# A change to a kernel

A Trainium2 kernel in raw Bass. Each change is traced through the code before it is run; then its result is given, and at the end why.

## The inputs

From the reference program:

~~~python
D_MODEL = 2048
BATCH = 1
SEQ = 128
DEPTH = 1
DEC_BATCH = 1
DEC_SEQ = 512
PAST_LEN = 256
GRID_W = 64
N_HEADS = 16
Q_LORA = 512
KV_LORA = 256
D_NOPE = 128
D_ROPE = 64
D_V = 128
ROPE_FREQS = D_ROPE // 4
ROPE_BASE = 10000.0
Q_BLOCK = 128
GM_WIDTH = 2048
GM_GROUPS = 8
GM_GC = GM_WIDTH // GM_GROUPS
CHUNK = 128
N_EXPERTS = 16
D_FF_EXPERT = D_MODEL // 2
EC_FACTOR = 2
IN_SPLITS = (Q_LORA, KV_LORA, D_ROPE, GM_WIDTH, GM_WIDTH, D_MODEL, D_MODEL)
IN_WIDTH = sum(IN_SPLITS)
EPS = 1e-6
kernel_name = "hybrid_mla_gmlp_ec_diffusion_step"
_drawn_inputs = setup_inputs
def setup_inputs(seed: int = 0) -> dict:
    key = jax.random.key(seed)
    ks = jax.random.split(key, 32)
    f = jnp.float32
    nrm = lambda k, shape, s: jax.random.normal(k, shape, f) * s
    L, D, H = DEPTH, D_MODEL, N_HEADS
    return {
        'x_prompt': nrm(ks[0], (BATCH, SEQ, D), 1.0),
        'x_sample': nrm(ks[1], (DEC_BATCH, DEC_SEQ, D), 1.0),
        'c': nrm(ks[2], (DEC_BATCH, D), 1.0),
        'cache_ckv': nrm(ks[3], (DEC_BATCH, L, PAST_LEN, KV_LORA), 1.0),
        'cache_krope': nrm(ks[4], (DEC_BATCH, L, PAST_LEN, D_ROPE), 1.0),
        'c_ctx': nrm(ks[5], (D,), 1.0),
        'g_attn': 1.0 + nrm(ks[6], (L, D), 0.02),
        'g_ffn': 1.0 + nrm(ks[7], (L, D), 0.02),
        'w_ada': nrm(ks[8], (L, D, 6 * D), 0.5 * D ** -0.5),
        'b_ada': nrm(ks[9], (L, 6 * D), 0.02),
        'w_in': nrm(ks[10], (L, D, IN_WIDTH), D ** -0.5),
        'g_qa': 1.0 + nrm(ks[11], (L, Q_LORA), 0.02),
        'w_qb': nrm(ks[12], (L, Q_LORA, H * (D_NOPE + D_ROPE)), Q_LORA ** -0.5),
        'g_kv': 1.0 + nrm(ks[13], (L, KV_LORA), 0.02),
        'w_uk': nrm(ks[14], (L, KV_LORA, H, D_NOPE), KV_LORA ** -0.5),
        'w_uv': nrm(ks[15], (L, KV_LORA, H, D_V), KV_LORA ** -0.5),
        'w_o_mla': nrm(ks[16], (L, H * D_V, D), (H * D_V) ** -0.5),
        'g_sgu': 1.0 + nrm(ks[17], (L, GM_WIDTH), 0.02),
        'w_s': nrm(ks[18], (L, GM_GROUPS, CHUNK, CHUNK), CHUNK ** -0.5),
        'b_s': 1.0 + nrm(ks[19], (L, GM_GROUPS, CHUNK), 0.02),
        'w_o_gm': nrm(ks[20], (L, GM_WIDTH, D), GM_WIDTH ** -0.5),
        'w_out': nrm(ks[21], (L, D, D), D ** -0.5),
        'w_router': nrm(ks[22], (L, D, N_EXPERTS), D ** -0.5),
        'w_e1': nrm(ks[23], (L, N_EXPERTS, D, D_FF_EXPERT), D ** -0.5),
        'w_e3': nrm(ks[24], (L, N_EXPERTS, D, D_FF_EXPERT), D ** -0.5),
        'w_e2': nrm(ks[25], (L, N_EXPERTS, D_FF_EXPERT, D), D_FF_EXPERT ** -0.5),
        'g_final': 1.0 + nrm(ks[26], (D,), 0.02),
    }
def setup_inputs(seed=0):
    import zlib
    import numpy as np
    out = dict(_drawn_inputs(seed))
    spreads = {}
    factors = {'cache_ckv': 8.0,
     'cache_krope': 8.0,
     'g_attn': 2.893,
     'g_ffn': 8.0,
     'g_qa': 8.0,
     'w_qb': 2.703,
     'g_kv': 2.708,
     'w_uk': 3.105,
     'g_sgu': 8.0,
     'b_s': 8.0,
     'g_final': 2.896}
    for name, (base, spread) in spreads.items():
        noise = np.random.default_rng([zlib.crc32(name.encode()), seed]).standard_normal(out[name].shape)
        drawn = base * np.exp(spread * noise) if base else spread * noise
        out[name] = __import__('jax').numpy.asarray(drawn.astype(out[name].dtype))
    for name, factor in factors.items():
        out[name] = (out[name] * factor).astype(out[name].dtype)
    return out
~~~

## The kernel

This version passes the check below. Parts that the changes do not touch are left out, as marked.

~~~python
from contextlib import ExitStack
import numpy as np
import concourse.bass as bass
from concourse import mybir
ALU = mybir.AluOpType
ACT = mybir.ActivationFunctionType
AX = mybir.AxisListType
F32 = mybir.dt.float32
F32R = mybir.dt.float32r
U32 = mybir.dt.uint32
P = 128
D = 2048
KT = D // P
N_CTX, N_LAT = 128, 512
N_TOK = N_CTX + N_LAT
TT = N_TOK // P
# ... lines 17 to 24 left out
EXPERTS, D_FF = 16, D // 2
CAP_LAT, CAP_CTX = 2 * N_LAT // EXPERTS, 2 * N_CTX // EXPERTS
SLOTS = CAP_LAT + CAP_CTX
NC = 512
KG = 4
PIECE = KG * NC
# ... lines 31 to 41 left out
        self.hi, self.split, self.used = sem(f"{name}_hi"), sem(f"{name}_split"), sem(f"{name}_used")
# ... lines 43 to 45 left out
        self.nc, self.at = nc, at
# ... lines 47 to 72 left out
def product(pe, out, x_hi, x_lo, w_hi, w_lo, first, last):
    pe.matmul(out, x_hi, w_hi, start=first, stop=False)
    pe.matmul(out, x_hi, w_lo, start=False, stop=False)
    return pe.matmul(out, x_lo, w_hi, start=False, stop=last)
# ... lines 77 to 81 left out
def dense_piece(pe, st, n, g, wslot, W, x_hi, x_lo, acc, acc_ready, acc_free, evacuated, width=NC):
# ... lines 83 to 99 left out
def phase_front(nc, M, I, W, O):
    m = Map(nc, M.phase_at)
    hT_at = m.at
    M.hT_hi = m.new("hT_hi", [P, KT, N_TOK], F32R)
    M.hT_lo = m.new("hT_lo", [P, KT, N_TOK], F32R)
    M.hT_end = m.at
    half = 4 * (KT // 2) * N_TOK
# ... lines 107 to 115 left out
    M.qk_at = m.at
# ... lines 117 to 133 left out
    M.qaT_hi, M.qaT_lo = (m.new(f"qaT_{h}", [P, KG, N_TOK], F32R) for h in ("hi", "lo"))
    m.at = kr_at
    M.krT_hi, M.krT_lo = (m.new(f"krT_{h}", [P, N_KEY], F32R) for h in ("hi", "lo"))
# ... lines 137 to 142 left out
    M.wv_at = m.at = kr_at + 2 * 4 * N_KEY
# ... lines 144 to 159 left out
    M.hw_raw = [part.new(f"hw_raw{n}", [P, split_width(n) + (0 if n else 2 * HW_V)], F32) for n in range(2)]
    M.hw_hi, M.hw_lo = (part.new(f"hw_{h}", [P, 2, HW_K + HW_N + HW_R], F32R) for h in ("hi", "lo"))
    first = Map(nc, M.phase_at)
    M.third_v = [first.new(f"v_{h}2", [P, KEYT, D_V], F32R) for h in ("hi", "lo")]
    M.ckvT_hi, M.ckvT_lo = (first.new(f"ckvT_{h}", [P, 2, N_KEY], F32R) for h in ("hi", "lo"))
    M.rope_table = Map(nc, W.hi_at + 8 * PIECE).new("rope_cols_sb", [P, 2, N_TOK], F32)
    M.hw_in, M.kv_in, M.tab_in = [M.pool_sem("hw_in0"), M.pool_sem("hw_in1")], M.pool_sem("kv_in"), M.pool_sem("tab_in")
    N_CH = 2 + 4 * D // NC
# ... lines 168 to 174 left out
    with ExitStack() as ctx:
# ... lines 176 to 190 left out
        st_sem = [M.pool_sem(f"in_store{t}") for t in range(TT)]
        b_in, mod_out = M.pool_sem("i_b_in"), M.pool_sem("i_mod_out")
        consts, consts2, past_in = M.pool_sem("qk_consts"), M.pool_sem("gm_consts"), M.pool_sem("past_in")
        ctx_out, gv_in, back_in = M.pool_sem("ctx_out"), M.pool_sem("gv_in"), M.pool_sem("qk_back_in")
        q_out, kv_out = [M.pool_sem(f"q_out{b}") for b in range(3)], [M.pool_sem(f"kv_out{b}") for b in range(2)]
        g_out = [M.pool_sem(f"gm_out{t}") for t in range(TT)]
        M.front_stored = [(st_sem[t], 16 * n_stores(N_CH)) for t in range(TT)] + [(mod_out, 64 * BLOCKS)]
# ... lines 198 to 213 left out
        def _(sp):
# ... lines 215 to 218 left out
            def load_ada(n):
                if n >= 4:
                    sp.wait_ge(a_used, n - 3)
                sp.dma_start(W.stage[:, n % 4, :], I["w_ada1"][n // A1, n % A1]).then_inc(a_in[n % 4], 16)
# ... lines 223 to 228 left out
            def load_ada2(n):
# ... lines 230 to 233 left out
                sp.dma_start(W.stage[:, n % 2, :], I["w_ada2"][n // KT, n % KT]).then_inc(b_landed[n % 2], 16)
# ... lines 235 to 261 left out
        def _(pool):
            pool.memset(M.ident[:], 0.0).then_inc(ident0, 1)
# ... lines 264 to 355 left out
        def _(act):
# ... lines 357 to 368 left out
            def rows(g):
# ... lines 370 to 644 left out
        def _(pe):
# ... lines 646 to 707 left out
            def k_turn(t):
# ... lines 709 to 716 left out
                pe.transpose(ps[6 + t % 2][:, 2 * P:3 * P], kr[:, t, :], M.ident[:]).then_inc(k_tr, 1)
# ... lines 718 to 787 left out
def phase_heads(nc, M, I, W):
# ... lines 789 to 797 left out
    m.at = W.hi_at + 8 * PIECE + 4 * 2 * N_TOK
# ... lines 799 to 801 left out
    M.x_raw_at = M.phase_at + 4 * (2 * KT + KG) * N_TOK
    M.x_raw = Map(nc, M.x_raw_at).new("xT_raw", [P, 2, KG, N_TOK], F32)
    M.proj_w_in, M.proj_x_in = [M.pool_sem(f"proj_w_in{b}") for b in range(4)], [M.pool_sem(f"proj_x_in{b}") for b in range(2)]
    M.x_hi, M.x_lo = (Map(nc, M.phase_at + 4 * h * KT * N_TOK).new(f"xT_{name}", [P, KT, N_TOK], F32R) for h, name in enumerate(("hi", "lo")))
    M.first_w_lo = Map(nc, M.phase_at + 4 * 2 * KT * N_TOK).new("w_first_lo", [P, PIECE], F32R)
# ... lines 807 to 821 left out
    with ExitStack() as ctx:
        sem = phase_semaphores(ctx, nc, M)
        pair = [ctx.enter_context(nc.psum_tensor(f"h_ps{b}", [P, 2, NC], F32)) for b in range(4)]
# ... lines 825 to 830 left out
        o_out, tab_in = [M.pool_sem("o_out0"), M.pool_sem("o_out1")], M.tab_in
        first_x_hi, first_w_hi = sem("first_x_hi"), sem("first_w_hi")
        M.o_out = o_out
# ... lines 834 to 850 left out
        def v_halves(n, h):
            first = n - n % 2
# ... lines 853 to 855 left out
        def own(n):
# ... lines 857 to 861 left out
        def cols(u):
            return slice(2 * (u % 2), 2 * (u % 2) + 1)
        @block.sync
        def _(sp):
# ... lines 866 to 871 left out
            for a in range(HEADS):
# ... lines 873 to 878 left out
                if a == HEADS - 2:
                    sp.wait_ge(pv, HEADS)
                    sp.dma_start(W.stage[:, 0, :], I["w_o_gm"][0, 0]).then_inc(M.proj_w_in[0], 16)
                    for n in range(1, KG):
                        sp.dma_start(W.stage[:, n, :], I["w_o_gm"][0, n]).then_inc(M.proj_w_in[n], 16)
# ... lines 884 to 890 left out
        def _(act):
# ... lines 892 to 906 left out
            def evac_qr(n):
                act.wait_ge(rot_sum, 2 * (n // 2) + 2)
                act.activation(qr[n % 2][own(n), :], rot[n // 2 % 2][own(n), :], ACT.Copy).then_inc(e_hi, 1)
# ... lines 910 to 918 left out
            def exp(a, u):
# ... lines 920 to 922 left out
                act.activation(prob[u % 2][:].rearrange("p (c n) -> p c n", c=2), lat_scores(a, u), ACT.Exp, bias=red[:, 1, cols(u)],
                               scale=SM_SCALE, accum_out=red[:, 2, cols(u)]).then_inc(exp_ok, 1)
# ... lines 925 to 992 left out
            act.activation(W.hi[:, 0, :], W.stage[:, 0, :], ACT.Copy).then_inc(first_w_hi, 1)
            evac_o(LAST)
        @block.vector
        def _(dve):
            lo = lambda out, src, hi: dve.tensor_tensor(out, src, hi.bitcast(F32), ALU.subtract)
# ... lines 998 to 1022 left out
            def evac_qr(n):
                dve.wait_ge(e_hi, 4 * n + 2 if n else 3)
                lo(qr[n % 2][own(n + 1), :], rot[n // 2 % 2][own(n), :], qr[n % 2][own(n), :]).then_inc(e_lo, 1)
# ... lines 1026 to 1035 left out
            def top(a, u):
# ... lines 1037 to 1040 left out
                dve.tensor_reduce(red[:, 0, cols(u)], lat_scores(a, u), AX.XY, ALU.max).then_inc(mx_ok, 1)
# ... lines 1042 to 1044 left out
            def divide(a, u):
# ... lines 1046 to 1051 left out
                dve.tensor_scalar(prob[u % 2][:], prob[u % 2][:], red[:, 3, cols(u)], None, ALU.mult).then_inc(p_ok, 1)
# ... lines 1053 to 1118 left out
        def _(pe):
# ... lines 1120 to 1162 left out
            def scores(a, u):
# ... lines 1164 to 1181 left out
                rows = bass.ts(u + 1, P)
# ... lines 1183 to 1256 left out
def phase_projects(nc, M, I, W):
    m = Map(nc, M.phase_at)
    x_hi, x_lo = M.x_hi, M.x_lo
    m.at += 2 * 4 * KT * N_TOK
    side = m.new("side", [P, TT, NC], F32)
    assert m.at == M.x_raw_at
    x_raw = M.x_raw
    m.at += 4 * 2 * KG * N_TOK
    more = m.new("more", [P, TT, NC], F32)
    turned = Map(nc, W.hi_at + 8 * PIECE).new("m_turned", [P, 2, KG, P], F32)
    rows = Map(nc, W.lo_at + 8 * PIECE)
    gate, gain = rows.new("gate1", [P, 2, NC], F32), rows.new("gain2", [P, 2, NC], F32)
# ... lines 1269 to 1272 left out
    M.shift_logit = m.new("shift_logit", [P, 2, EXPERTS], F32)
    M.squares = m.new("x_squares", [P, D // NC, TT], F32)
    M.logitT = m.new("logitT", [P, N_TOK], F32)
    M.logits = m.new("logits", [P, TT * EXPERTS], F32)
    M.part_sum = m.new("part_sum", [P, EXPERTS], F32)
# ... lines 1278 to 1285 left out
    M.xg = [[wide(first_xg[:, i, t, :]) for t in range(TT)] for i in range(2)]
    M.xg.append([wide(third_xg[:, t, :] if t < 4 else more[:, t, :]) for t in range(TT)])
    M.xg.append([wide(last_xg[:, t, :]) for t in range(TT)])
    N_CH = D // NC
# ... lines 1290 to 1294 left out
    M.ew_landed = [M.pool_sem(f"ew_landed{n}") for n in range(8)]
    with ExitStack() as ctx:
# ... lines 1297 to 1302 left out
        side_in = [M.pool_sem(f"proj_side_in{t}") for t in range(TT)]
        gate_in, stored = M.pool_sem("proj_gate_in"), [M.pool_sem(f"proj_stored{t}") for t in range(TT)]
        turn_out = [M.pool_sem(f"proj_turn_out{b}") for b in range(2)]
        res, tr, tr_ev = sem("res"), sem("tr"), sem("tr_ev")
        w_r_in, shift_in, ones_ok = sem("w_router_in"), sem("shift2_in"), sem("ones_ok")
        gain_in, gain_ok, xg_ok, sq_ok = M.pool_sem("proj_gain_in"), sem("gain2_ok"), sem("xg_ok"), sem("sq_ok")
# ... lines 1309 to 1311 left out
        M.xn_stored, M.h2_stored = stored, [M.pool_sem(f"proj_h2_stored{i}") for i in range(D // NC)]
        clear_finished(nc, M)
        block = ctx.enter_context(nc.Block(no_gpsimd_drain=True))
        stage = lambda n: W.stage[:, n % 4, :]
# ... lines 1316 to 1329 left out
        def _(sp):
            def load_w(n):
                sp.wait_ge(w_split, n - 3)
                sp.dma_start(stage(n), WT[n // PER][(n % PER) // KG, n % KG]).then_inc(w_in[n % 4], 16)
# ... lines 1334 to 1346 left out
            for n in range(KG, N_PIECES):
# ... lines 1348 to 1358 left out
                    load_x(OUT, (r - PER + 5) // 4)
                if s > GM and r == 2:
                    load_x(s, 2)
                if s == MLA and r == 3:
# ... lines 1363 to 1369 stand in the diff
            def load(s, i, t):
                if s == OUT:
                    pool.dma_start(side[:, t, :], x_tile(I, t)[:, bass.ts(i, NC)]).then_inc(side_in[t], 16)
                else:
                    pool.dma_start(side[:, t, :], tile(M.acts, t, i, 3 * D if s == GM else 2 * D)).then_inc(side_in[t], 16)
                    if s == MLA:
                        pool.dma_start(more[:, t, :], tile(M.ma, t, i)).then_inc(side_in[t], 16)
# ... lines 1377 to 1380 left out
                for r in range(2):
                    pool.dma_start(gain[:, r, :], M.mod[r:r + 1, 4 * D + i * NC:4 * D + (i + 1) * NC].to_broadcast((P, NC))).then_inc(gain_in, 16)
                pool.dma_start(g_row, I["g_ffn"][:, bass.ts(i, NC)].to_broadcast((P, NC))).then_inc(gain_in, 16)
# ... lines 1384 to 1389 stand in the diff
            for t in range(TT - 1):
                load(GM, 0, t)
            pool.memset(M.part_sum[:], 0.0).then_inc(part_zero, 1)
            pool.wait_ge(part_zero, 1)
            for j in range(4):
                pool.tensor_copy(M.part_sum[32 * j:32 * j + EXPERTS, :], M.ident[32 * j:32 * j + EXPERTS, 32 * j:32 * j + EXPERTS]).then_inc(part_ok, 1)
            for c in range(3 * N_CH):
                s, i = c // N_CH, c % N_CH
                for t in range(TT):
# ... lines 1399 to 1404 left out
                    elif s != MLA:
# ... lines 1406 to 1417 left out
                for t in range(TT):
                    if c + 1 < 3 * N_CH:
# ... lines 1420 to 1425 left out
                        load((c + 1) // N_CH, (c + 1) % N_CH, t)
# ... lines 1427 to 1430 left out
        def _(act):
            def weights(n):
# ... lines 1433 to 1438 left out
                act.activation(W.hi[:, n % 2, :], stage(n), ACT.Copy).then_inc(w_h, 1)
# ... lines 1440 to 1498 left out
            act.activation(ones[:, 0:1], M.ident[:, 0:1], ACT.Sqrt)
# ... lines 1500 to 1503 left out
        def _(dve):
            sub = lambda out, src, hi: dve.tensor_tensor(out, src, hi.bitcast(F32), ALU.subtract)
            def weights(n):
                dve.wait_ge(w_h, n + 1)
                sub(W.lo[:, n % 2, :], stage(n), W.hi[:, n % 2, :]).then_inc(w_split, 1)
# ... lines 1509 to 1520 left out
            def gained(i, t):
# ... lines 1522 to 1528 left out
                dve.tensor_tensor(M.xg[i][t], wide(side[:, t, :]), wide(gain[:, min(t, 1), :]), ALU.mult).then_inc(xg_ok, 1)
# ... lines 1530 to 1615 left out
        def _(pe):
# ... lines 1617 to 1634 left out
            def turn(i, t):
# ... lines 1636 to 1644 left out
                for j in range(KG):
                    ins = pe.transpose(ps[5 + n % 2][:, bass.ts(j, P)], more[:, t, bass.ts(j, P)], M.ident[:])
                ins.then_inc(tr, 1)
            def turn_xg(i, t):
# ... lines 1649 to 1656 left out
                for j in range(KG):
                    ins = pe.transpose(out[:, bass.ts(j, P)], M.xg[i][t][:, j, :], M.ident[:])
                ins.then_inc(xg_tr, 1)
            def route(i, t):
# ... lines 1661 to 1668 left out
                for j in range(KG):
                    own = slice(32 * j, 32 * j + 32)
                    out = ps[L_BANK[t]][own, 0:P] if i == N_CH - 1 else ps[7][own, bass.ts(t - 1, P)] if t else ps[6][own, 0:P]
# ... lines 1672 to 1717 left out
def phase_experts(nc, M, I, W, O):
    PB, NP = 8, 24
    N0 = 2 * PB
    SEL = 3 * EXPERTS
    LEAD, NS, NW = 3, 8, 3
    X_END = 4 * KT * N_TOK
    m = Map(nc, M.phase_at)
    xg = m.new("xg", [SLOTS, D + 16], F32)
    xT_hi, xT_lo = (m.new(f"xgT_{h}", [P, KT, SLOTS], F32R) for h in ("hi", "lo"))
# ... lines 1727 to 1734 left out
    assert m.at <= M.phase_at + X_END
# ... lines 1736 to 1743 left out
    rows = m.new("rows", [SLOTS, EXPERTS], U32)
    cur_g = m.new("rows_gather", [SLOTS, 1], U32)
# ... lines 1746 to 1752 left out
    hT_raw = Map(nc, m.at).new("hiddenT_raw", [P, HK, SLOTS], F32)
# ... lines 1754 to 1759 left out
    own = m.new("r_from_first", [CAP_LAT, EXPERTS], F32)
    pick_f = m.new("r_picked", [CAP_LAT, EXPERTS], F32)
    mine = m.new("r_lists", [CAP_LAT, 2, SEL], F32)
    assert m.at <= M.phase_at + 2 * X_END + X_END // 4 * 3 + 4 * 4 * NC
    rows_lat, rows_ctx = m.new("rows_lat", [CAP_LAT, 1], U32), m.new("rows_ctx", [CAP_CTX, 1], U32)
    inv_rows = m.new("r_inv_rows", [P, TT, 16], F32)
    fst, rst = m.new("f_stats", [P, 5, TT], F32), m.new("last_stats", [SLOTS, 5], F32)
    assert m.at <= M.phase_at + 2 * X_END + X_END // 4 * 3 + 6144
    g_final = Map(nc, M.phase_at + 2 * X_END + X_END // 4 * 3 + 6144).new("g_final_rows", [P, D], F32)
    f_x = [[Map(nc, M.phase_at + at).new(f"f_x{b}{h}", [P, D // 2], F32) for h, at in enumerate(ats)] for b, ats in enumerate((
        (X_END, X_END + 2 * D), (2 * X_END + X_END // 4 + 4 * D, 2 * X_END + X_END // 4 + 6 * D), (2 * X_END + X_END // 4 + 8 * D, X_END + X_END // 4 + 3 * 4 * PIECE)))]
    f_x.append([Map(nc, M.phase_at + 4 * (D + 16) + h * 4 * KT * SLOTS).new(f"f_x3{h}", [P, D // 2], F32) for h in range(2)])
    f_x.append([Map(nc, M.phase_at + 4 * (D + 16) + 2 * 4 * KT * SLOTS + h * 4 * D_FF).new(f"f_x4{h}", [P, D // 2], F32) for h in range(2)])
    N_F = len(f_x)
# ... lines 1774 to 1786 stand in the diff
        sum2, var, std, inv, warm = (sem(f"r_{n}") for n in ("sum2", "var", "std", "inv", "warm"))
        log_ok, top, neg, ex, ex_inv, aff_ok, aff_tr, backs, picked, picks, pick_tr, pick_ok = (
            sem(f"r_{n}") for n in ("log_ok", "top", "neg", "ex", "ex_inv", "aff_ok", "aff_tr", "backs", "picked", "picks", "pick_tr", "pick_ok"))
        shift_in, x_sc, inv_out, issued = sem("r_shift_in"), sem("e_x_scaled"), M.pool_sem("r_inv_out"), sem("r_issued")
        f_in, f_out, g_in = [M.pool_sem(f"f_in{b}") for b in range(N_F)], [M.pool_sem(f"f_out{b}") for b in range(N_F)], sem("f_g_in")
        f_sq, f_sum, f_var, f_std, f_inv, f_ok, rows_y_ok, last_out = (
            *(sem(f"f_{n}") for n in ("sq", "sum", "var", "std", "inv", "ok", "rows")), M.pool_sem("last_out"))
        l_x, l_sq, l_sum, l_var, l_std, l_inv, l_ok, l_warm, l_half, l_raw = (sem(f"last_{n}") for n in ("x", "sq", "sum", "var", "std", "inv", "ok", "warm", "half", "raw"))
        clear_finished(nc, M)
        block = ctx.enter_context(nc.Block(no_gpsimd_drain=True))
        E13 = [I[n] for n in ("w_e1", "w_e3")]
        E2 = I["w_e2"]
        @block.sync
        def _(sp):
            def load(n, slot, src):
                load_piece(sp, s, n, slot, stage(slot), src)
            def first(e, n, j0):
                for which in range(2):
                    for q in range(PB):
                        load(n + PB * which + q, (j0 + PB * which + q) % NS, E13[which][e, q])
            def last(e, n, j0):
                for c in range(2):
# ... lines 1809 to 1814 stand in the diff
            for a, b, r in ((0, CAP_LAT, 1), (CAP_LAT, SLOTS, 0)):
                sp.dma_start(shift[a:b, :], M.mod[r:r + 1, 3 * D:4 * D].to_broadcast((b - a, D))).then_inc(shift_in, 16)
            for q in range(4, PB):
# ... lines 1818 to 1826 stand in the diff
            with sp.Fori(0, EXPERTS - 2) as i:
                first(i + 1, NP * i + N0, 0)
                last(i, NP * i + N0 + 2 * PB, 2 * PB)
            n0 = NP * (LAST - 1) + N0
            for q in range(PB):
                load(n0 + q, q, E13[0][LAST, q])
            sp.dma_start(g_final[:], I["g_final"].rearrange("(a n) -> a n", a=1).to_broadcast((P, D))).then_inc(g_in, 16)
            last(LAST - 1, n0 + PB, 0)
            for q in range(PB):
                load(n0 + 2 * PB + q, q, E13[1][LAST, q])
            last(LAST, n0 + 3 * PB, 0)
        @block.gpsimd
        def _(pool):
            pool.sem_inc(y_free, 1)
            pool.sem_inc(x_tr, 3)
            def gather(e):
                pool_wait(pool, x_tr, 3 * e + 3, passed)
                pool.wait_ge(issued, 1)
                pool.tensor_copy(cur_g[:], rows[:, bass.ds(e, 1)]).then_inc(idx_g, 1)
                pool_wait(pool, idx_g, e - 2, passed)
                pool.indirect_dma_start(out=xg[:], out_offset=None, in_=M.h2,
# ... lines 1848 to 1858 stand in the diff
                pool_wait(pool, idx_s, 2 * e + 2, passed)
            def scatter(e):
                pool_wait(pool, y_ev, 2 * e + 3, passed)
                pool.indirect_dma_start(out=M.xn, out_offset=bass.IndirectOffsetOnAxis(ap=cur_s[:, 0:1], axis=0),
# ... lines 1863 to 1873 stand in the diff
                gather(i + 3)
                scatter(i)
            for e in range(LAST - 2, LAST):
                columns_of(e)
# ... lines 1878 to 1881 left out
            pool.tensor_copy(cur_s[:], rows[:, LAST:LAST + 1]).then_inc(idx_s, 1)
# ... lines 1883 to 1885 left out
            pool.indirect_dma_start(out=xg[:, 0:D], out_offset=None, in_=M.xn,
                                    in_offset=bass.IndirectOffsetOnAxis(ap=cur_s[:, 0:1], axis=0)).then_inc(gathered, 16)
            for t in range(TT):
                if t == 3:
                    pool_wait(pool, s.used, NW + NP * (LAST - 1) + N0 + 3 * PB, passed)
# ... lines 1891 to 1901 left out
            pool.indirect_dma_start(out=O["y_prompt"][0], out_offset=bass.IndirectOffsetOnAxis(ap=rows_ctx[:, 0:1], axis=0),
                                    in_=xg[CAP_LAT:SLOTS, 0:D], in_offset=None).then_inc(last_out, 16)
            for t in range(1, TT):
                pool.wait_ge(f_out[t], 32)
            pool.indirect_dma_start(out=O["y_sample"][0], out_offset=bass.IndirectOffsetOnAxis(ap=rows_lat[:, 0:1], axis=0),
                                    in_=xg[0:CAP_LAT, 0:D], in_offset=None).then_inc(last_out, 16)
# ... lines 1908 to 1918 stand in the diff
            def hi(n, j, i):
                slot = j % NS
                uses = j // NS + 1 if i is None else N0 // NS + NP // NS * i + j // NS + 1
                w = j % NW if i is None else (N0 + j) % NW
                piece_hi(act, s, n, slot, uses, W.hi[:, w, :], stage(slot))
            def rows_hi(e, g):
                act.wait_ge(x_tr, 3 * e + g + 4)
                dst, src = turned_rows(e, g, True)
                act.activation(dst, src, ACT.Copy).then_inc(x_hi, 1)
            def silu(e):
                act.wait_ge(s.used, NW + PB if isinstance(e, int) and e == 0 else NW + N0 + NP * (e - 1) + PB)
# ... lines 1930 to 1934 left out
            def body(i, rows=True):
                n0 = NP * i + N0
                for j in range(NP):
# ... lines 1938 to 1942 left out
                    if j == 16 and rows:
                        rows_hi(i + 2, 0)
                        rows_hi(i + 2, 1)
                    if j == 20 and rows:
                        rows_hi(i + 2, 2)
            act.wait_ge(var, 1)
            act.activation(st[:, 2, :], st[:, 1, :], ACT.Sqrt).then_inc(std, 1)
            act.activation(sm[:, 2, 0:1], M.ident[:, 0:1], ACT.Exp).then_inc(warm, 1)
            act.wait_ge(warm, 1)
            act.wait_ge(neg, 1)
# ... lines 1953 to 1966 stand in the diff
                    rows_hi(1, 0)
                    rows_hi(1, 1)
                if j == PB + 5:
                    rows_hi(1, 2)
# ... lines 1971 to 1988 left out
            def l_square(h):
# ... lines 1990 to 1994 left out
                act.activation(pair[0][0:SLOTS], xg[:, bass.ts(h, D // 2)].rearrange("p (c n) -> p c n", c=2), ACT.Square,
                               accum_out=rst[:, h:h + 1]).then_inc(l_sq, 1)
            n0 = NP * (LAST - 1) + N0
            for j in range(4 * PB):
# ... lines 1999 to 2004 left out
                if j == 8:
                    act.activation(rst[:, 3:4], M.ident[0:SLOTS, 0:1], ACT.Sqrt).then_inc(l_warm, 1)
# ... lines 2007 to 2024 left out
        def _(dve):
            dve.sem_inc(s.split, NS)
            sub = lambda out, src, part: dve.tensor_tensor(out, src, part.bitcast(F32), ALU.subtract)
            def lo(n, j, i):
                slot = j % NS
                w = j % NW if i is None else (N0 + j) % NW
                piece_lo(dve, s, n, W.lo[:, w, :], stage(slot), W.hi[:, w, :])
            def rows_lo(e, g):
                dve.wait_ge(x_hi, 3 * e + g + 1)
# ... lines 2034 to 2040 stand in the diff
                dve.scalar_tensor_tensor(xg[:, c], xg[:, c], xg[:, D:D + 1], shift[:, c], ALU.mult, ALU.add).then_inc(x_sc, 1)
            def hidden(e):
                dve.wait_ge(s.used, NW + N0 if isinstance(e, int) and e == 0 else NW + N0 + NP * (e - 1) + 2 * PB)
# ... lines 2044 to 2050 left out
            def out(e, c, n_end):
                dve.wait_ge(s.used, NW + n_end)
# ... lines 2053 to 2055 left out
                half = lambda t: t[:, bass.ts(c, D // 2)].rearrange("p (c n) -> p c n", c=2)
                dve.scalar_tensor_tensor(half(y), pair[2 + c][0:SLOTS, :, :], cur_gate[:], half(gate2), ALU.mult, ALU.mult).then_inc(y_ev, 1)
            def body(i, rows=True):
                n0 = NP * i + N0
                for j in range(NP):
# ... lines 2061 to 2063 left out
                    if j in (9, 10, 11) and rows:
                        rows_scaled(i + 2, j - 9)
                    if j == 15:
                        hidden(i + 1)
                    if j == 16 and rows:
                        rows_lo(i + 2, 0)
                        rows_lo(i + 2, 1)
                    if j == 19:
                        out(i, 0, n0 + 2 * PB + 4)
                    if j == 20 and rows:
                        rows_lo(i + 2, 2)
# ... lines 2075 to 2077 left out
            half = lambda i: M.squares[:, 2 * i:2 * i + 2, :]
            dve.tensor_tensor(half(0), half(0), half(1), ALU.add).then_inc(sum2, 1)
# ... lines 2080 to 2094 left out
            dve.tensor_copy(inv_rows[:], st[:, 3, :].rearrange("p (t n) -> p t n", n=1).to_broadcast((P, TT, 16))).then_inc(inv, 1)
# ... lines 2096 to 2131 left out
            dve.tensor_tensor(own[:], mine[:, 0, lat], back_v, ALU.is_ge).then_inc(picked, 1)
            dve.scalar_tensor_tensor(pick_f[:], mine[:, 1, lat], -float(N_LAT // 2), back_i, ALU.add, ALU.subtract).then_inc(picked, 1)
            dve.tensor_copy(rows[CAP_LAT:SLOTS, :], mine[0:CAP_CTX, 1, ctx]).then_inc(pick_ok, 1)
            dve.tensor_copy(gates[CAP_LAT:SLOTS, :], mine[0:CAP_CTX, 0, ctx]).then_inc(pick_ok, 1)
            dve.wait_ge(picked, n + 4)
            dve.tensor_tensor(pick_f[:], pick_f[:], own[:], ALU.mult).then_inc(picked, 1)
            dve.wait_ge(picked, n + 5)
            dve.scalar_tensor_tensor(rows[0:CAP_LAT, :], back_i, float(N_CTX + N_LAT // 2), pick_f[:], ALU.add, ALU.add).then_inc(pick_ok, 1)
            dve.tensor_tensor(gates[0:CAP_LAT, :], mine[:, 0, lat], back_v, ALU.max).then_inc(pick_ok, 1)
            dve.scalar_tensor_tensor(rows_lat[:], pair[2][0:CAP_LAT, 1, SEL - 1:SEL], float(N_LAT // 2), pick_f[:, EXPERTS - 1:EXPERTS], ALU.add, ALU.add).then_inc(rows_y_ok, 1)
            dve.tensor_copy(rows_ctx[:], mine[0:CAP_CTX, 1, 2 * EXPERTS - 1:2 * EXPERTS]).then_inc(rows_y_ok, 1)
            dve.wait_ge(issued, 1)
# ... lines 2144 to 2156 stand in the diff
                    rows_lo(1, 0)
                    rows_lo(1, 1)
                if j == PB + 5:
                    rows_lo(1, 2)
# ... lines 2161 to 2177 left out
            def l_add(h):
                dve.wait_ge(gathered, 16 * EXPERTS + 16)
                dve.wait_ge(y_ev, 2 * LAST + 2 + h)
                c = bass.ts(h, D // 2)
                dve.tensor_tensor(xg[:, c], xg[:, c], y[:, c], ALU.add).then_inc(l_x, 1)
            def last_hidden(c):
# ... lines 2184 to 2186 left out
                else:
                    dve.wait_ge(s.used, NW + n0 + 3 * PB)
# ... lines 2189 to 2225 left out
            for h in range(2):
                c = bass.ts(h, D // 2)
                dve.scalar_tensor_tensor(xg[:, c], xg[:, c], rst[:, 4:5], g_final[0:SLOTS, c], ALU.mult, ALU.mult).then_inc(l_ok, 1)
        @block.tensor
        def _(pe):
            pe.sem_inc(s.used, NW)
            pe.sem_inc(y_ev, 1)
            def turn_rows(e, g):
                pe.wait_ge(x_sc, 3 * e + g + 1)
                first = isinstance(e, int) and e == 0
                if g == 0 and not first:
                    pe.wait_ge(sil_ok, e)
                if g == 2 and not first:
# ... lines 2239 to 2253 stand in the diff
                pe.wait_ge(y_ev, 2 * e + 1)
                for k in range(HK):
                    ins = pe.transpose(pair[3][:, k // (HK // 2), bass.ts(k % (HK // 2), SLOTS)], hid[:, bass.ts(k, P)], M.ident[0:SLOTS, 0:SLOTS])
                ins.then_inc(h_tr, 1)
            def last_up(n, w):
                pe.wait_ge(s.split, n + 1 + NS)
                for c in range(2):
                    for j in range(2):
                        k = KT - 2 + j
                        cols = slice(j * D_FF + c * NC, j * D_FF + (c + 1) * NC)
                        ins = product(pe, pair[1][0:SLOTS, c, :], xT_hi[:, k, :], xT_lo[:, k, :], W.hi[:, w, cols], W.lo[:, w, cols], False, k == KT - 1)
                    ins.then_inc(s.used if c else l_half, 1)
            def last_turn(c):
                pe.wait_ge(hid_ok, LAST + 1 + c)
                pe.wait_ge(y_ev, 2 * LAST + 1)
                for k in range(HK // 2):
                    ins = pe.transpose(pair[3][:, c, bass.ts(k, SLOTS)], hid[:, c * NC + k * P:c * NC + (k + 1) * P], M.ident[0:SLOTS, 0:SLOTS])
                ins.then_inc(h_tr, 1)
            def down(e, n, c, q, w):
# ... lines 2273 to 2275 left out
                for j in range(2):
                    k = 2 * q + j
                    for cc in range(2):
                        cols = slice(j * D // 2 + cc * NC, j * D // 2 + (cc + 1) * NC)
                        ins = product(pe, pair[2 + c][0:SLOTS, cc, :], hT_hi[:, k, :], hT_lo[:, k, :], W.hi[:, w, cols], W.lo[:, w, cols], k == 0, k == HK - 1)
                ins.then_inc(s.used, 1)
            def down_plain(c, q, j):
                pe.wait_ge(s.landed[j % NS], 16 * (N0 // NS + NP // NS * (LAST - 1) + j // NS + 1))
                for jj in range(2):
                    k = 2 * q + jj
                    for cc in range(2):
                        cols = slice(jj * D // 2 + cc * NC, jj * D // 2 + (cc + 1) * NC)
                        ins = pe.matmul(pair[2 + c][0:SLOTS, cc, :], hT_raw[:, k, :], stage(j % NS)[:, cols], start=(k == 0), stop=(k == HK - 1))
                ins.then_inc(s.used, 1)
            def body(i, turned=(xT_hi, xT_lo), rows=True):
# ... lines 2291 to 2293 left out
                for q in range(PB):
                    up(n0 + q, q, (N0 + q) % NW, pair[0], *turned)
                turn_hidden(i)
                for q in range(PB):
                    up(n0 + PB + q, q, (N0 + PB + q) % NW, pair[1], *turned)
                for c in range(2):
                    for q in range(PB // 2):
                        j = 2 * PB + 4 * c + q
                        down(i, n0 + j, c, q, (N0 + j) % NW)
                        if j == 16 and rows:
                            turn_rows(i + 2, 0)
                            turn_rows(i + 2, 1)
                        if j == 20 and rows:
                            turn_rows(i + 2, 2)
            for i in range(2):
                pe.wait_ge(aff_ok, 3)
                pe.transpose(pair[2][0:SEL, 0, bass.ts(i, P)], aff[:, i, :], M.ident[:]).then_inc(aff_tr, 1)
            pe.wait_ge(picked, 3 * (CAP_LAT // 8) - 2)
            pe.transpose(pair[3][0:CAP_LAT, 0, 0:SEL], val[:], M.ident[0:SEL, 0:SEL]).then_inc(pick_tr, 1)
            pe.wait_ge(picks, 1)
            pe.transpose(pair[3][0:CAP_LAT, 1, 0:SEL], idx_f[:], M.ident[0:SEL, 0:SEL]).then_inc(pick_tr, 1)
# ... lines 2315 to 2327 stand in the diff
                    turn_rows(1, 0)
                    turn_rows(1, 1)
                if q == 5:
                    turn_rows(1, 2)
# ... lines 2332 to 2337 left out
            for q in range(PB):
                up(n0 + q, q, (N0 + q) % NW, pair[0])
                if q == 4:
                    turn_hidden(LAST - 1)
            for c in range(2):
                for q in range(PB // 2):
                    j = PB + 4 * c + q
                    down(LAST - 1, n0 + j, c, q, (N0 + j) % NW)
            for q in range(PB - 1):
                j = 2 * PB + q
                up(n0 + j, q, (N0 + j) % NW, pair[1])
            last_up(n0 + 3 * PB - 1, (N0 + 3 * PB - 1) % NW)
            last_turn(0)
            last_turn(1)
            for c in range(2):
                for q in range(PB // 2):
# ... lines 2354 to 2358 left out
                    if j < 4 * PB - PLAIN:
                        down(LAST, n0 + j, c, q, (N0 + j) % NW)
# ... lines 2361 to 2379 left out
def build(nc, I, O, phases=99):
    outer = ExitStack()
    M, W = Names(), Names()
    M.finished = []
    M.pool_sem = lambda name: outer.enter_context(nc.semaphore(name))
    keep = Map(nc, SBUF_FROM)
    M.ident = keep.new("ident", [P, P], F32)
    M.c_st = keep.new("c_st", [P, KT, 32], F32)
    W.at = keep.at
    W.stage = keep.new("w_stage", [P, 4, PIECE], F32)
    W.hi_at = keep.at
    W.hi = keep.new("w_hi", [P, 3, PIECE], F32R)
    W.lo_at = keep.at
    W.lo = keep.new("w_lo", [P, 3, PIECE], F32R)
    M.phase_at = keep.at
    dram = lambda name, shape: nc.dram_tensor(name, shape, F32, kind="Internal").ap()
    M.mod = dram("mod", [2, 6 * D])
    M.acts = dram("acts", [N_TOK, 4 * D])
    M.oaT = dram("oaT", [D, N_TOK])
    M.ma = dram("ma", [N_TOK, D])
# ... lines 2400 to 2405 stand in the diff
    M.kvT_hi_d, M.kvT_lo_d = (rounded(f"kvT_{h}_d", [P, 3, N_KEY]) for h in ("hi", "lo"))
    todo = [lambda: phase_front(nc, M, I, W, O),
            lambda: phase_heads(nc, M, I, W),
# ... lines 2409 to 2417 left out
def laid_out(name, a):
    if name in ("w_o_mla", "w_o_gm", "w_out"):
        return pieces(a[0], NC)
    if name in ("w_e1", "w_e3"):
# ... lines 2422 to 2425 left out
def front_inputs(c, c_ctx, g_attn, w_ada, b_ada):
    w = w_ada[0].reshape(P, KT, 6 * D)
    first = w[:, :, 0:2 * D].reshape(P, A1, 2, 2, KG, 2, 2, P)
    first = first.transpose(4, 1, 0, 2, 3, 5, 6, 7).reshape(KG, A1, P, PIECE)
# ... lines 2430 to 2433 left out
    cols = np.concatenate([cs, by_tile(b[0:D]), by_tile(b[D:2 * D]), by_tile(g)], 1)
    b2 = np.zeros((4, 4, 32, NC), np.float32)
    b2[:, :, 0:2, :] = b[2 * D:].reshape(4, 4, 1, NC)
    return {"w_ada1": first, "w_ada2": rest, "front_cols": cols, "b_ada2": b2.reshape(4, P, NC)}
# ... lines 2438 to 2451 left out
def kernel(**inputs):
# ... lines 2453 to 2455 left out
    arrays, I, O = {}, {}, {}
    front = {n: np.asarray(inputs[n]) for n in ("c", "c_ctx", "g_attn", "w_ada", "b_ada")}
    mix = {n: np.asarray(inputs[n]) for n in ("cache_ckv", "cache_krope", "w_s", "b_s")}
    own = {n: np.asarray(inputs[n]) for n in ("w_qb", "w_uk", "w_uv")}
    rest = {n: a for n, a in inputs.items() if n not in own and n not in front and n not in mix and n != "w_in"}
# ... lines 2461 to 2465 left out
    for name, a in {**rest, **constants(), **front_inputs(**front), **mix_inputs(**mix), **head_weights(**own)}.items():
        a = np.ascontiguousarray(laid_out(name, np.asarray(a)))
        arrays[f"in_{name}"] = a
        I[name] = nc.dram_tensor(f"in_{name}", a.shape, mybir.dt.from_np(a.dtype), kind="ExternalInput").ap()
# ... lines 2470 to 2474 left out
~~~

## The check

Each version is built for the chip and then run in the instruction-level simulator with its race detector on. The run must end, and the outputs must be finite and agree with the reference within bounds. A version can fail by a data race, a semaphore race, a deadlock, NaN or inf, wrong values, a read of memory that it has not written, or a refusal by the build. The simulator fills memory that was never written with NaN and refuses most reads of bytes that still belong to an earlier tile.

## Change 1, to the kernel above

~~~diff
--- before.py
+++ after.py
@@ -1363,7 +1363,7 @@
                     load_x(s, 3)
             for q in range(4):
                 sp.wait_ge(w_split, N_PIECES - 3 + q)
-                sp.dma_start(W.stage[:, q, :], I["w_e1"][0, q]).then_inc(M.ew_landed[q], 16)
+                sp.dma_start(W.stage[:, q, :], I["w_e1"][0, KG + q]).then_inc(M.ew_landed[q], 16)
         @block.gpsimd
         def _(pool):
             tile = lambda ap, t, i, c0=0: ap[bass.ts(t, P), c0 + i * NC:c0 + (i + 1) * NC]
@@ -1384,6 +1384,8 @@
             def store_row(i, t):
                 pool.wait_ge(xg_ok, TT * i + t + 1)
                 pool.dma_start(M.h2[bass.ts(t, P), bass.ts(i, NC)].rearrange("p (j n) -> p j n", j=KG), M.xg[i][t]).then_inc(M.h2_stored[i], 16)
+                if i >= N_CH // 2:
+                    pool.dma_start(M.h2_back[bass.ts(t, P), bass.ts(i - N_CH // 2, NC)].rearrange("p (j n) -> p j n", j=KG), M.xg[i][t]).then_inc(M.h2_stored[i], 16)
             pool.memset(ones[:], 1.0).then_inc(ones_ok, 1)
             load(GM, 0, TT - 1)
             pool.wait_ge(w_used, 1)
@@ -1774,13 +1776,14 @@
     LAST = EXPERTS - 1
     stage = lambda slot: W.stage[:, slot, :] if slot < 4 else more_stage[slot - 4][:]
     TXG = ((0, 6), (6, 12), (12, 16))
-    TXG0 = ((0, 4), (4, 10), (10, 16))
+    TXG0 = ((8, 12), (12, 16), (0, 8))
+    FIRST = (4, 5, 6, 7, 0, 1, 2, 3)
     tiles_of = lambda e, g: (TXG0 if isinstance(e, int) and e == 0 else TXG)[g]
     with ExitStack() as ctx:
         sem = phase_semaphores(ctx, nc, M)
         pair = [ctx.enter_context(nc.psum_tensor(f"e_ps{b}", [P, 2, NC], F32)) for b in range(4)]
         s = Stream(sem, "ew", NS, NW, M.ew_landed)
-        gathered, scattered = M.pool_sem("gathered"), M.pool_sem("scattered")
+        gathered, scattered, first_half = M.pool_sem("gathered"), M.pool_sem("scattered"), M.pool_sem("first_half_gathered")
         idx_g, idx_s, passed, y_free, gate_in = sem("idx_g"), sem("idx_s"), sem("e_passed"), sem("y_free"), sem("gate2_in")
         x_tr, x_hi, x_lo, sil_ok, hid_ok, h_tr, h_hi, h_lo, y_ev = (
             sem(f"e_{n}") for n in ("x_tr", "x_hi", "x_lo", "sil_ok", "hid_ok", "h_tr", "h_hi", "h_lo", "y_ev"))
@@ -1809,6 +1812,7 @@
                     for q in range(PB // 2):
                         load(n + 4 * c + q, (j0 + 4 * c + q) % NS, E2[e, c, q])
             sp.wait_ge(inv, 2)
+            sp.dma_start(M.h2_back.rearrange("(t p) n -> p t n", p=P)[:, :, D // 2:D // 2 + 16], inv_rows[:]).then_inc(inv_out, 16)
             sp.dma_start(M.h2.rearrange("(t p) n -> p t n", p=P)[:, :, D:D + 16], inv_rows[:]).then_inc(inv_out, 16)
             for i in range(2):
                 sp.wait_ge(M.h2_stored[i], 16 * TT)
@@ -1818,9 +1822,10 @@
                 if q == PB - 1:
                     for t in range(TT):
                         sp.wait_ge(M.xn_stored[t], 16 * 2 * (D // NC))
-                load(q, q, E13[0][0, q])
+                load(q, q, E13[0][0, FIRST[q]])
             for a, b, r in ((0, CAP_LAT, 1), (CAP_LAT, SLOTS, 0)):
                 sp.dma_start(gate2[a:b, :], M.mod[r:r + 1, 5 * D:6 * D].to_broadcast((b - a, D))).then_inc(gate_in, 16)
+            sp.wait_ge(first_half, 16)
             sp.wait_ge(gathered, 16)
             for q in range(PB):
                 load(PB + q, q, E13[1][0, q])
@@ -1848,11 +1853,9 @@
                                         in_offset=bass.IndirectOffsetOnAxis(ap=cur_g[:, 0:1], axis=0)).then_inc(gathered, 16)
             def gather_first(e):
                 pool_wait(pool, x_tr, 3 * e + 3, passed)
-                pool.wait_ge(pick_ok, 4 if e else 3)
+                pool.wait_ge(pick_ok, 4)
                 pool.indirect_dma_start(out=xg[:], out_offset=None, in_=M.h2,
                                         in_offset=bass.IndirectOffsetOnAxis(ap=rows[:, e:e + 1], axis=0)).then_inc(gathered, 16)
-                if e == 0:
-                    pool.memset(cur_g[:], 0).then_inc(issued, 1)
             def columns_of(e):
                 pool.tensor_copy(cur_gate[:], gates[:, bass.ds(e, 1)]).then_inc(idx_s, 1)
                 pool.tensor_copy(cur_s[:], rows[:, bass.ds(e, 1)]).then_inc(idx_s, 1)
@@ -1863,11 +1866,16 @@
                                         in_=y[:], in_offset=None, compute_op=ALU.add).then_inc(scattered, 16)
                 pool_wait(pool, scattered, 16 * e + 16, y_free)
             for i in range(D // NC):
-                pool.wait_ge(M.h2_stored[i], 16 * TT)
-            pool.wait_ge(inv_out, 16)
+                pool.wait_ge(M.h2_stored[i], 16 * TT * (1 if i < 2 else 2))
+            pool.wait_ge(inv_out, 32)
             for t in range(TT):
                 pool.wait_ge(M.xn_stored[t], 16 * 2 * (D // NC))
-            for e in range(3):
+            pool.wait_ge(pick_ok, 3)
+            at = bass.IndirectOffsetOnAxis(ap=rows[:, 0:1], axis=0)
+            pool.indirect_dma_start(out=xg[:, D // 2:D + 16], out_offset=None, in_=M.h2_back, in_offset=at).then_inc(first_half, 16)
+            pool.memset(cur_g[:], 0).then_inc(issued, 1)
+            pool.indirect_dma_start(out=xg[:, 0:D // 2], out_offset=None, in_=M.h2[:, 0:D // 2], in_offset=at).then_inc(gathered, 16)
+            for e in range(1, 3):
                 gather_first(e)
             with pool.Fori(0, EXPERTS - 3) as i:
                 columns_of(i)
@@ -1908,11 +1916,13 @@
             pool.wait_ge(last_out, 32)
         def turn_bank(e, g):
             if isinstance(e, int) and e == 0:
-                return pair[2][:, 0, :] if g == 2 else pair[1][:, g, :]
+                return pair[2][:, :, 0:4 * SLOTS] if g == 2 else pair[1][:, g, :]
             return pair[0][:, g % 2, :]
         def turned_rows(e, g, hi):
             a, b = tiles_of(e, g)
             own = (xT2_hi, xT2_lo) if isinstance(e, int) and e == 1 else (xT_hi, xT_lo)
+            if isinstance(e, int) and e == 0 and g == 2:
+                return own[0 if hi else 1][:, a:b, :].rearrange("p (c k) n -> p c k n", c=2), turn_bank(e, g).rearrange("p c (k n) -> p c k n", n=SLOTS)
             return own[0 if hi else 1][:, a:b, :], turn_bank(e, g)[:, 0:(b - a) * SLOTS].rearrange("p (k n) -> p k n", n=SLOTS)
         @block.scalar
         def _(act):
@@ -1953,14 +1963,16 @@
             act.activation(logits[:], logits[:], ACT.Exp).then_inc(ex, 1)
             for j in range(LEAD):
                 if j == 2:
-                    act.wait_ge(M.h2_stored[2], 16 * TT)
+                    act.wait_ge(M.h2_stored[2], 32 * TT)
                 hi(j, j, None)
             act.wait_ge(picked, 3 * (CAP_LAT // 8) - 2)
             act.activation(val_r[:], val[:, ::-1], ACT.Copy).then_inc(backs, 1)
-            for g in range(3):
-                rows_hi(0, g)
+            rows_hi(0, 0)
+            rows_hi(0, 1)
             for j in range(N0):
                 hi(j + LEAD, j + LEAD, None)
+                if j == 1:
+                    rows_hi(0, 2)
                 if j == 7:
                     silu(0)
                 if j == PB + 2:
@@ -2034,7 +2046,10 @@
                 dst, src = turned_rows(e, g, False)
                 sub(dst, src, turned_rows(e, g, True)[0]).then_inc(x_lo, 1)
             def rows_scaled(e, g):
-                if g == 0:
+                first = isinstance(e, int) and e == 0
+                if first and g == 0:
+                    dve.wait_ge(first_half, 16)
+                elif g == (2 if first else 0):
                     dve.wait_ge(gathered, 16 * e + 16)
                 a, b = tiles_of(e, g)
                 c = slice(a * P, b * P)
@@ -2144,13 +2159,16 @@
             lo(0, 0, None)
             lo(1, 1, None)
             dve.wait_ge(shift_in, 32)
-            for g in range(3):
-                rows_scaled(0, g)
-            for g in range(3):
-                rows_lo(0, g)
+            rows_scaled(0, 0)
+            rows_scaled(0, 1)
+            rows_lo(0, 0)
+            rows_lo(0, 1)
             lo(2, 2, None)
+            rows_scaled(0, 2)
             for j in range(N0):
                 lo(j + LEAD, j + LEAD, None)
+                if j == 1:
+                    rows_lo(0, 2)
                 if j in (4, 5, 6):
                     rows_scaled(1, j - 4)
                 if j == PB + 2:
@@ -2239,15 +2257,16 @@
                     pe.wait_ge(x_lo, 3 * e + 1)
                 a, b = tiles_of(e, g)
                 for k in range(a, b):
-                    ins = pe.transpose(turn_bank(e, g)[:, bass.ts(k - a, SLOTS)], xg[:, bass.ts(k, P)], M.ident[0:SLOTS, 0:SLOTS])
+                    bank = turn_bank(e, g)[:, (k - a) // 4] if first and g == 2 else turn_bank(e, g)
+                    ins = pe.transpose(bank[:, bass.ts((k - a) % 4 if first and g == 2 else k - a, SLOTS)], xg[:, bass.ts(k, P)], M.ident[0:SLOTS, 0:SLOTS])
                 ins.then_inc(x_tr, 1)
-            def up(n, q, w, out, t_hi=xT_hi, t_lo=xT_lo):
+            def up(n, q, w, out, t_hi=xT_hi, t_lo=xT_lo, first=0, last=KT - 1):
                 pe.wait_ge(s.split, n + 1 + NS)
                 for j in range(2):
                     k = 2 * q + j
                     for c in range(2):
                         cols = slice(j * D_FF + c * NC, j * D_FF + (c + 1) * NC)
-                        ins = product(pe, out[0:SLOTS, c, :], t_hi[:, k, :], t_lo[:, k, :], W.hi[:, w, cols], W.lo[:, w, cols], k == 0, k == KT - 1)
+                        ins = product(pe, out[0:SLOTS, c, :], t_hi[:, k, :], t_lo[:, k, :], W.hi[:, w, cols], W.lo[:, w, cols], k == first, k == last)
                 ins.then_inc(s.used, 1)
             def turn_hidden(e):
                 pe.wait_ge(hid_ok, e + 1)
@@ -2315,13 +2334,15 @@
             pe.wait_ge(backs, 2)
             pe.transpose(pair[2][0:CAP_LAT, 0, 0:SEL], val_r[:], M.ident[0:SEL, 0:SEL])
             pe.transpose(pair[2][0:CAP_LAT, 1, 0:SEL], idx_r[:], M.ident[0:SEL, 0:SEL]).then_inc(pick_tr, 1)
-            for g in range(3):
-                turn_rows(0, g)
-            for q in range(PB):
+            turn_rows(0, 0)
+            turn_rows(0, 1)
+            for n, q in enumerate(FIRST):
                 for g in range(3):
                     if TXG0[g][0] == 2 * q:
                         pe.wait_ge(x_lo, g + 1)
-                up(q, q, q % NW, pair[0])
+                up(n, q, n % NW, pair[0], first=2 * FIRST[0], last=2 * FIRST[-1] + 1)
+                if n == 1:
+                    turn_rows(0, 2)
             for q in range(PB):
                 up(PB + q, q, (PB + q) % NW, pair[1])
                 if q == 2:
@@ -2400,6 +2421,7 @@
     M.mT = dram("mT", [D, N_TOK])
     M.xn = dram("xn", [N_TOK, D])
     M.h2 = dram("h2", [N_TOK, D + 16])
+    M.h2_back = dram("h2_back", [N_TOK, D // 2 + 16])
     M.obT = dram("obT", [D, N_TOK])
     rounded = lambda name, shape: nc.dram_tensor(name, shape, F32R, kind="Internal").ap()
     M.qaT_hi_d, M.qaT_lo_d = (rounded(f"qaT_{h}_d", [TT, P, KG * P]) for h in ("hi", "lo"))
~~~

### Trace

1. The hunks in order.
 - Projects, sp tail: the w_e1 preload takes pieces KG+q = 4..7 into stage slots 0..3.
 - `store_row`: for i >= 2, a second store of `M.xg[i][t]` into `M.h2_back`, on the same `M.h2_stored[i]`.
 - Experts: `TXG0` becomes ((8,12),(12,16),(0,8)); `FIRST` and the semaphore `first_half` are new.
 - sp: an extra `inv_rows` store to `h2_back`; `load(q, q, E13[0][0, FIRST[q]])`; an added wait on `first_half`.
 - pool: `gather_first` loses its e==0 branch; the waits become `16 * TT * (1 if i < 2 else 2)` and 32; two half gathers for expert 0.
 - `turn_bank`/`turned_rows`: g==2 of expert 0 spans both banks of `pair[2]`.
 - act, dve, pe: group 2 is moved to after two pieces; `up` gets `first`/`last`.
 - `build`: DRAM `h2_back` [640, 1040].

2. Piece order. The preload fills slots 0..3 with pieces 4..7. The loop `for q in range(4, PB)` loads slots 4..7 with `FIRST[4..7]` = 0..3. On PE, n=0 gives q=4, so k=8,9; n=3 gives k=14,15; n=4 gives k=0,1; n=7 gives k=6,7. The slot, `s.split` count and W slot `n % NW` all use n, so operand and data agree. `first=8` sets start at k=8; `last=2*3+1=7` stops at k=7, the last issued. Start falls once per bank c, and the first product of each bank is k=8, j=0. The accumulation is whole.

3. Is `FIRST` or `first` shadowed? In the sp block `def first(e, n, j0)` is separate; `up`'s keyword `first` is local. In `turn_rows` `first = isinstance(...)` is a local of that function, and the bank line uses it. In `rows_scaled` it is local too. Other `up` calls pass `out` and optionally `*turned`, so the defaults 0 and 15 hold.

4. Store counts. For i in 2,3 each tile has two increments of 16, so the totals are 2*16*5 = 160 = 32*TT; i in 0,1 keep 80. The pool waits `16 * TT * (1 if i < 2 else 2)`. The act wait for i=2 becomes `32 * TT`. On sp, `for i in range(2)` still waits 80 for i<2, right. Could a left-out waiter use `h2_stored[3]` at 80? The sp lines after `for i in range(2)` run into `for a, b, r`, and one left-out line sits between 1818 and `if q == PB - 1`; line 1817 is `for q in range(4, PB)`, the rest left out. If that part waits on `h2_stored` for i=2 or 3 at 80, a partial wait would result. The printed context shows lines 1818 to 1826 as the hunk, beginning `if q == PB - 1`; so 1817 directly precedes 1818 and nothing lies between.

5. What do those waits protect? W.hi slot 2 overlies xg tiles. The `hi(j)` at j==2 waits for store 2 in full, both destinations, since 160 needs all ten DMAs. sp waits h2_stored 0 and 1, whose xg tiles have one store each. The tile `xg[2]` includes `more` and a third region; `xg[3]` is `last_xg`. Which expert buffers lie over `xg[3]`? The pool waits for i=3 at 160 before any gather writes `xg`. Buffers written earlier, such as `st`, `logits`, `aff`, `val`, `shift`, gate2: their places are partly left out. In the unaltered code, writes before the pool gather were ordered against store 3 only by waits that are printed or left out. Between lines 1971 and 2131 a wait of the old value would be in the diff only if changed; every use in the diff was changed, and unseen lines are not guessed at.

6. `h2_back` writers and reader. `store_row` for i=2 covers columns 0..511 and i=3 covers 512..1023; `inv_rows` covers 1024..1039. Gather into `xg[:, 1024:2064]` is 1040 wide, matching `h2_back`'s row. So xg columns 1024..2047 take h2 columns 1024..2047, and xg[:, D] takes the inverse. `wait_ge(inv_out, 32)` covers both stores, full counts only, since sum 32 needs both. Good.

7. Second gather: `in_=M.h2[:, 0:D // 2]`, rows at pitch 2064. Does the indirect offset use the sliced width 1024 or the tensor row 2064? The existing `gathered` tail uses `in_=M.xn` whole into `xg[:, 0:D]`, no slice. With axis 0 the index is multiplied by a row step; with a step taken from the AP it is 2064, with a product of the sliced shape 1024. The printed lines carry no source-sliced case, and the Trainium skill does not say. The AP model, a list of [step, count] per dimension, carries 2064 for dim 0. This stays as the riskiest point about values.

8. `first_half` and `gathered`. `gathered` receives 16 from expert 0's second gather, then 16 from expert 1 and 2, so `16*e+16` keeps its meaning. Could expert 1's gather in flight fill expert 0's count? `gather_first(1)` waits x_tr through `pool_wait(pool, x_tr, 3*1+3, passed)`, with `x_tr` raised by 3 at start, so it needs three group turns of expert 0, which need `rows_scaled(0,2)` and hence gathered 16. Ordered.

9. Write into xg by the second gather while DVE scales columns 1024..2047 in place: byte ranges are disjoint, [0,1024) against [1024,2064). The old `memset(cur_g)` raising `issued` now sits between the two gathers. `issued` is waited for on DVE before `lo(0)` and in `gather`. Its likely purpose is to keep the DVE from holding the shared port during descriptor generation; that is timing only. As to data, `cur_g` is re-written in `gather` after `issued`, so its ordering still holds.

10. Pick order: rows column 0 is needed; `pick_ok` 3 now sits ahead of the gather, and `gather_first(1)` waits 4. `rows` needs increments: rows ctx, gates ctx, rows lat, gates lat; the DVE completes them in order, so 3 means rows lat is done. Same value as before.

11. PSUM. Group 0 uses pair[1] bank 0, group 1 bank 1, each 4 tiles * 80 = 320 columns of 512. Group 2 uses pair[2] both banks, 4 tiles each, 320 columns. For k=0..7, `(k-a)//4` gives 0 or 1 and the column is `(k-a)%4`*80. The read view `pair[2][:, :, 0:320]` rearranged "p c (k n) -> p c k n" is [128,2,4,80]; the destination `[:, 0:8, :]` rearranged to (c k) is the same shape. Four dims, legal under the ISA's 4-D pattern.

12. Do earlier readers of pair[2] finish? `pair[2][0:CAP_LAT, 0 and 1]` hold the reversed picks; the last DVE reader of bank 1 is `rows_lat`, reading `pair[2][0:CAP_LAT, 1, ...]`, and `pick_ok` 4 (gates) reads bank 0. Before, group 2 wrote only bank 0; now bank 1 as well. PE's `turn_rows(0,2)` waits x_sc 3, an increment from DVE after `wait_ge(issued, 1)`, later in the in-order DVE queue than `rows_lat`. Strict FIFO and the drain between ops put `rows_lat`'s read before the scale completes. As a chain, `x_sc` from a later DVE instruction covers it; the previously used bank 0 had gates' read just as `rows_lat` now. Closed.

13. Who writes pair[2] next? `down(0, ...)`, after `hidden(0)` and turned rows. `rows_lo(0,2)` reads pair[2] and PE waits `x_lo` 3 at q=0. Pair[1]: `up(PB+q)` start writes after n=7, behind `x_lo` 3. Closed.

14. Engine order for deadlock. ACT: hi 0,1,2, rows_hi(0,0),(0,1), then hi 3 (needs s.used 1 beyond NW), hi 4 (used 2), then rows_hi(0,2). PE: turn 0,1; up n=0 (waits x_lo 1), n=1, up then `turn_rows(0,2)`. Piece n=1 is q=5, k=10,11, group 0. DVE: rows_lo 0,1, lo 2, rows_scaled(0,2), lo 3, lo 4, rows_lo(0,2). hi 4 needs two used pieces: n=0 and n=1, both ahead of turn 2. PE n=2 is q=6, TXG0[1][0]=12=2*6, waits x_lo 2; n=4 is q=0, waits x_lo 3. No cycle. sp's wait on both halves precedes the E13[1] loads; pool does not wait on those before the two gathers.

15. Semaphore order within x_sc, x_tr, x_hi, x_lo stays group order 0,1,2. `rows_scaled(1, 0)` at j=4 follows j=1. `turn_rows(0,2)`'s conditions for `not first` are skipped. `rows_scaled` reads `xg[:, D:D+1]`, which is the first gather's column: covered by `first_half`. `rows_scaled(0,2)` reads it again, unchanged.

16. DRAM outputs of sp: the `h2_back` store is issued after `inv` 2, as for h2. `store_row` sources are released only by `h2_stored`; pool semaphores persist between phases. No space growth in SBUF.

17. Weighing: counts, banks, piece order and queues close. The riskiest new access is the column-sliced gather from `M.h2[:, 0:D // 2]`, closed by the AP's own row step together with `gathered` 16 before `rows_scaled(0, 2)`; left-out `h2_stored` waits remain a small doubt. The forecast is a pass.

Verdict before the run: it passes the check (chance of passing: 73 in 100).

### Result

The version was refused by the build.

~~~text
AssertionError: indirect_dma_start: the indexed AP [[2064, 640], [1, 1024]] (in_ when in_offset is given, out when out_offset is given) must be contiguous. The chip reads each indexed row at base + index * (product of the sizes after the offset axis) and ignores the AP's strides. Index a contiguous view instead, for example flatten the tensor and multiply the indices by the real row stride.
  line 2434, in build: phase()
  line 2432, in <lambda>: lambda: phase_experts(nc, M, I, W, O)]
  line 1843, in phase_experts: @block.gpsimd
  line 1877, in _: pool.indirect_dma_start(out=xg[:, 0:D // 2], out_offset=None, in_=M.h2[:, 0:D // 2], in_offset=at).then_inc(gathered, 16)
~~~

## Trying a fix

Step 7 raised this doubt and step 17 wrongly closed it: `[[2064, 640], [1, 1024]]` is `M.h2[:, 0:D // 2]`, while the chip would step 1024 per index. The repair here supplies a contiguous 1024-wide table; a copy on `sp` leaves store counts alone. `M.h2_back` is already contiguous.

~~~diff
--- before.py
+++ after.py
@@ -1817,4 +1817,5 @@
             for i in range(2):
                 sp.wait_ge(M.h2_stored[i], 16 * TT)
+            sp.dma_start(M.h2_front, M.h2[:, 0:D // 2]).then_inc(inv_out, 16)
             for a, b, r in ((0, CAP_LAT, 1), (CAP_LAT, SLOTS, 0)):
                 sp.dma_start(shift[a:b, :], M.mod[r:r + 1, 3 * D:4 * D].to_broadcast((b - a, D))).then_inc(shift_in, 16)
@@ -1868,5 +1869,5 @@
             for i in range(D // NC):
                 pool.wait_ge(M.h2_stored[i], 16 * TT * (1 if i < 2 else 2))
-            pool.wait_ge(inv_out, 32)
+            pool.wait_ge(inv_out, 48)
             for t in range(TT):
                 pool.wait_ge(M.xn_stored[t], 16 * 2 * (D // NC))
@@ -1875,5 +1876,5 @@
             pool.indirect_dma_start(out=xg[:, D // 2:D + 16], out_offset=None, in_=M.h2_back, in_offset=at).then_inc(first_half, 16)
             pool.memset(cur_g[:], 0).then_inc(issued, 1)
-            pool.indirect_dma_start(out=xg[:, 0:D // 2], out_offset=None, in_=M.h2[:, 0:D // 2], in_offset=at).then_inc(gathered, 16)
+            pool.indirect_dma_start(out=xg[:, 0:D // 2], out_offset=None, in_=M.h2_front, in_offset=at).then_inc(gathered, 16)
             for e in range(1, 3):
                 gather_first(e)
@@ -2423,4 +2424,5 @@
     M.h2 = dram("h2", [N_TOK, D + 16])
     M.h2_back = dram("h2_back", [N_TOK, D // 2 + 16])
+    M.h2_front = dram("h2_front", [N_TOK, D // 2])
     M.obT = dram("obT", [D, N_TOK])
     rounded = lambda name, shape: nc.dram_tensor(name, shape, F32R, kind="Internal").ap()
~~~

The indexed table becomes a whole [640, 1024] tensor, so index times 1024 is its row. Its copy follows both full waits on `h2_stored` 0 and 1, and three stores of 16 make 48, so the pool waits for all of them. No SBUF byte or semaphore is added. What may still show is a fault that the refusal hid: a left-out waiter on `h2_stored` or `inv_out`, or bank 1 of `pair[2]`. A pass is more likely than not. Chance of passing: 70 in 100.

The patched version passed the check.

The passing run confirms that the contiguous `M.h2_front` cures the fault for the check; the patched version was not run on a chip. The patch orders more than the first gather needs: both gathers for expert 0 now wait for the copy through `inv_out` at 48, though the first reads only `M.h2_back`. `store_row` could instead fill `M.h2_front` from `M.xg[i][t]`, with the counts raised. The run tested all hunks together.

## Why change 1 failed

The rule comes from the message: an indexed AP must be contiguous, because the chip takes the product of the sizes after the offset axis as the row size and ignores the AP's strides. Before the change, expert 0 was gathered by `gather_first(0)` from the whole of `M.h2`, where the row size and the row step agree. The gather from `M.h2_back` passes for the same reason, with rows of 1040 elements.

On a chip. The build refuses this version, so no program exists and nothing reaches a chip.

The trace in hindsight. Step 7 found the place and put the right question: "a step taken from the AP it is 2064, with a product of the sliced shape 1024". Step 17 closed it with "the AP's own row step", resting on step 7's remark that the AP carries 2064 for dim 0. That an AP can hold a stride does not show that an indirect DMA uses it. The printed code gave a hint: the other indirect DMAs shown in full index whole views, such as `M.h2`, `M.xn` and `O["y_sample"][0]`, and the change itself builds `M.h2_back` as a separate tensor, yet slices `M.h2` for the other half.

Step 4 says that a left-out line sits before `if q == PB - 1`; that is false, as the end of the same step finds, since that line is 1818. Step 5 says that "every use in the diff was changed"; that is false, since the wait on `sp` for `M.h2_stored[0]` and `M.h2_stored[1]` stands there unchanged, and rightly so. Step 9's purpose for `issued` is a guess that no printed line states, and its "byte ranges" are column ranges, disjoint all the same. Step 12's argument does not bear on the result.

To carry over. When a change gives an indirect DMA a new AP on its indexed side, check that this AP is contiguous; the build refuses it otherwise. For a column slice, compare the row step of its tensor with the product of the sliced sizes after the offset axis: if they differ, the AP is not contiguous.
